# A change to a kernel

A Trainium2 kernel in Tile. Each change is traced through the code before it is run; then its result is given, and at the end why.

## The inputs

From the reference program:

~~~python
D_MODEL = 1024
BATCH = 1
SEQ = 256
DEPTH = 2
N_HEADS_A = 8
HEAD_DIM_A = 64
KV_LATENT = 256
IDX_HEADS = 8
IDX_DIM = 64
TOPK_MAX = 256
Q_BLOCK = 128
SSM_D_INNER = 1024
SSM_HEADS = 16
SSM_HEAD_DIM = SSM_D_INNER // SSM_HEADS
SSM_GROUPS = 2
SSM_STATE = 128
SSM_CONV = 4
SSM_CHUNK = 128
SC_WIDTH = D_MODEL
SC_CONV = 3
D_FF = -(-8 * D_MODEL // (3 * 256)) * 256
EPS = 1e-6
A_SIZES = (N_HEADS_A * HEAD_DIM_A, KV_LATENT, IDX_HEADS * IDX_DIM, IDX_DIM, IDX_HEADS)
B_SIZES = (SSM_D_INNER, SSM_D_INNER + 2 * SSM_GROUPS * SSM_STATE, SSM_HEADS)
D_IN_EVEN = sum(A_SIZES) + sum(B_SIZES)
D_OUT_EVEN = N_HEADS_A * HEAD_DIM_A + SSM_D_INNER
DEPTH_2 = 1
HEAD_DIM = 64
FOX_HEADS = 8
SWA_HEADS = 8
SWA_KV_HEADS = 2
SWA_GROUP = SWA_HEADS // SWA_KV_HEADS
WINDOW = 128
ROPE_THETA = 10000.0
N_GROUPS = 8
EXPERTS_PER_GROUP = 8
N_EXPERTS = N_GROUPS * EXPERTS_PER_GROUP
TOP_K = 2
D_EXPERT = D_MODEL // 2
MOE_BLOCK = 128
FOX_W = FOX_HEADS * HEAD_DIM
N_IN = sum(IN_SPLITS)
def setup_inputs(seed=0):
    out = dict(first_inputs(seed))
    for name, value in second_inputs(seed + 1).items():
        if name != "x":
            out[name + "_2"] = value
    return out
def setup_inputs(seed=0):
    import zlib
    import numpy as np
    out = dict(_drawn_inputs(seed))
    spreads = {}
    factors = {'l0_kv_norm': 5.283,
     'l1_ffn_norm': 3.944,
     'b_gate_2': 8.0,
     'attn_sinks_2': 5.156,
     'b_group_2': 8.0,
     'b_expert_2': 7.894,
     'l0_conv_b': 2.671,
     'l0_ssm_norm': 3.369}
    for name, (base, spread) in spreads.items():
        noise = np.random.default_rng([zlib.crc32(name.encode()), seed]).standard_normal(out[name].shape)
        drawn = base * np.exp(spread * noise) if base else spread * noise
        out[name] = __import__('jax').numpy.asarray(drawn.astype(out[name].dtype))
    for name, factor in factors.items():
        out[name] = (out[name] * factor).astype(out[name].dtype)
    return out
~~~

## The kernel

This version passes the check below. Parts that the changes do not touch are left out, as marked.

~~~python
from contextlib import ExitStack
import itertools
import numpy as np
import concourse.bass as bass
import concourse.tile as tile
from concourse import mybir
F32 = mybir.dt.float32
F32R = mybir.dt.float32r
BF16 = mybir.dt.bfloat16
I32 = mybir.dt.int32
AF = mybir.ActivationFunctionType
ALU = mybir.AluOpType
AX = mybir.AxisListType
PSUM = bass.MemoryType.PSUM
P = 128
T = 256
D = 1024
# ... lines 18 to 25 left out
NE = 64
# ... lines 27 to 35 left out
DBANK = "wk"
NLAST = 3
MAGIC = 1.5 * 2.0 ** 23
TWO_PI = (6.28125, 0.0019350051879882812, 2 * np.pi - 6.28125 - 0.0019350051879882812)
KEPT_COLS = [
    ("ident", 128), ("iota4", 128), ("rev", 8), ("g_ffn2", 8), ("g_moe", 8), ("g_fin2", 8), ("brout", 72),
# ... lines 42 to 53 left out
    at, o = {}, 0
    for n, w in cols:
        at[n] = (o, w)
# ... lines 57 to 66 left out
class Turn:
    units = HALVES
    def __init__(self, net, gain, head=None):
        self.net, self.gain = net, gain
# ... lines 71 to 73 left out
        self.ss = net.sm.tile([P, 2], F32, tag="ss", name="ss")
    def part(self, b, cols):
        net, nc = self.net, self.net.nc
        k0, k1 = (c // P for c in cols)
        ps = net.flip(b, range(k0, k1))
# ... lines 79 to 81 left out
        nc.scalar.activation(self.xh[:, ks, dst], xg, AF.Copy)
# ... lines 83 to 85 left out
    def done(self, b):
        self.net.square(self.ss, b)
    def rstd(self):
        return self.net.rstd_of(self.net.sm, self.ss, 2, D, "rstd")
class FinalTurn(Turn):
    def __init__(self, net):
        super().__init__(net, net.gain2)
        self.ss2 = net.sm.tile([P, 2], F32, tag="ss", name="ss2")
    def done(self, b):
        super().done(b)
        x = self.net.x[:, b]
        self.net.nc.vector.tensor_tensor(x, x, self.net.fn, op=ALU.mult)
        self.net.square(self.ss2, b)
class Routing:
# ... lines 100 to 102 left out
    def __init__(self, net):
        self.net, mp = net, net.moe
# ... lines 105 to 107 left out
        net.keys = mp.tile([P, 2, 2], F32, name="keys")
        self.rstd = mp.tile([P, 2], F32, name="rstd3")
        self.ss = mp.tile([P, 2], F32, name="ss3")
        self.lg = mp.tile([P, 2, 72], F32, name="lg")
        self.xT = [mp.tile([P, KT, P], F32, tag="xe", name="xT3", bufs=2) for _ in range(2)]
        self.ps, self.rest = {}, {}
    def part(self, b, cols):
        net, nc = self.net, self.net.nc
        k0, k1 = (c // P for c in cols)
        ps = net.flip(b, range(k0, k1))
# ... lines 118 to 121 left out
    def use(self, b, cols):
        net, nc = self.net, self.net.nc
        if not cols[0]:
            self.ps[b] = net.wk()
        for k in range(cols[0] // P, cols[1] // P):
            self.last = nc.tensor.matmul(self.ps[b][:, :72], self.xT[b][:, k], self.wr[:, k],
# ... lines 128 to 131 left out
    def done(self, b):
        net, nc = self.net, self.net.nc
        net.square(self.ss, b)
        rstd = net.rstd_of(net.moe, self.ss[:, b:b + 1], 1, D, self.rstd[:, b:b + 1])
# ... lines 136 to 141 left out
    def rows(self, b, cols):
        net, nc = self.net, self.net.nc
        c0, c1 = cols
        x = net.x[:, b, c0:c1].rearrange("p (q j) -> p j q", j=8)
        if b:
            rest = self.xT[0][:, c0 // P:c1 // P].rearrange("p k t -> p (k t)")
# ... lines 148 to 150 left out
        g = net.xg[b][0][:, :, c0 // 8:c1 // 8]
        nc.scalar.activation(g, x, AF.Copy)
        nc.vector.tensor_tensor(rest, x, g, op=ALU.subtract)
    def rows2(self, b, cols):
        nc, rest = self.net.nc, self.rest[b, cols]
        g = [t[:, :, cols[0] // 8:cols[1] // 8] for t in self.net.xg[b]]
        nc.scalar.activation(g[1], rest, AF.Copy)
        nc.vector.tensor_tensor(g[2], rest, g[1], op=ALU.subtract)
class Net:
# ... lines 160 to 166 left out
    def c(self, name, a=0, b=None):
        cst, (o, w) = next((t, at[name]) for t, at in ((self.kept, KO), (self.cst, DO), (self.cst0, LO)) if name in at)
        return cst[:, o + a:o + (w if b is None else b)]
# ... lines 170 to 172 left out
    def chunk(self, src, n=1024):
# ... lines 174 to 179 left out
        nc.sync.dma_start(raw[:, :n], src)
        hi = self.parts.tile([P, 1024], F32R, tag="whi", name="whi")
        lo = self.parts.tile([P, 1024], F32R, tag="wlo", name="wlo")
        nc.scalar.activation(hi[:, :n], raw[:, :n], AF.Copy)
# ... lines 184 to 187 left out
        mm(ps, sh, mh, start=start, stop=False, **kw)
        mm(ps, sh, ml, start=False, stop=False, **kw)
        mm(ps, sl, mh, start=False, stop=stop, **kw)
    def acc(self):
        return self.psA.tile([P, 512], F32, tag="acc", name="acc")
    def wk(self):
        return self.psB.tile([P, 512], F32, tag="wk", name="wk")
    def btype(self, srcs, xh, xl, first=None, ps=None):
        ps = self.acc() if ps is None else ps
# ... lines 197 to 222 left out
    def row_of(self, cols, dst):
        n = len(cols)
        ps = self.wk()
        for i, col in enumerate(cols):
            self.nc.tensor.matmul(ps[:, i * P:(i + 1) * P], col.to_broadcast([P, P]), self.c("ident"),
                                  start=True, stop=True)
        self.nc.scalar.copy(dst, ps[:, :n * P])
    def out_chunk(self, src, accs, yh, yl, kt, first):
        hi, lo = self.chunk(src)
# ... lines 232 to 236 left out
    def residual(self, accs, b, cols, scale=None):
        nc, (c0, c1) = self.nc, cols
        xs, acc = self.x[:, b, c0:c1], accs[b][c0 // 512][:, c0 % 512:c0 % 512 + c1 - c0]
        if scale is None:
            nc.vector.tensor_tensor(xs, acc, xs, op=ALU.add)
        else:
            nc.vector.scalar_tensor_tensor(xs, acc, scale[:, b:b + 1], xs, op0=ALU.mult, op1=ALU.add)
    def out_last(self, srcs, ys, accs, first, turn, scale=None, loaded=None):
        parts = [self.chunk(src) for src in srcs]
# ... lines 246 to 248 left out
        for b in range(2):
            for cols in units[b]:
                half, n, sl = cols[0] // 512, 0, slice(*cols)
                for (hi, lo), (yh, yl, kt) in zip(parts, ys):
                    self.mm3(accs[b][half][:, cols[0] - 512 * half:cols[1] - 512 * half],
                             yh[:, kt, b * P:b * P + P], yl[:, kt, b * P:b * P + P],
                             hi[:, sl], lo[:, sl], first and n == 0, n == len(ys) - 1,
                             skip_group_check=cols[0] % 512 > 0)
                    n += 1
                if not b:
                    self.residual(accs, b, cols, scale)
# ... lines 260 to 266 left out
        for cols in units[1]:
            with self.tc.high_priority(offset=HURRY):
                self.residual(accs, 1, cols, scale)
# ... lines 270 to 275 left out
    def square(self, ss, b):
        junk = self.xt.tile([P, D], BF16, tag="xg", name="junk", bufs=2)
        self.nc.scalar.activation(junk, self.x[:, b], AF.Square, accum_out=ss[:, b:b + 1])
    def flip(self, b, ks):
        ps = self.wk()
        for i, k in enumerate(ks):
            self.nc.tensor.transpose(ps[:, i * P:i * P + P], self.x[:, b, k * P:k * P + P], self.c("ident"))
# ... lines 283 to 289 left out
        nc.vector.tensor_tensor(rest, ps, b[0], op=ALU.subtract)
# ... lines 291 to 300 left out
    def head_pairs(self, q4):
        return [([4 * q4 + par, 4 * q4 + 2 + par], slice(par * 64, par * 64 + 64),
                 self.wk().rearrange("p (h s) -> p h s", h=2)) for par in range(2)]
    def attend(self, pool, b, qT, kT, v, vcol, mask, oh, ol, bias=None, sinks=None):
# ... lines 305 to 307 left out
        def scores(q4):
            pairs = self.head_pairs(q4)
            for _, _, ps in pairs:
                nc.tensor.matmul(ps[:, :, :ns], self.negI, mask[:, None, :ns].to_broadcast([P, 2, ns]),
                                 start=True, stop=False)
            if bias is not None:
                for hs, _, ps in pairs:
# ... lines 315 to 321 left out
        def softmax(hs, rows, ps):
# ... lines 323 to 329 left out
            for j in range(2):
                nc.scalar.activation(pt[:, j, :ns], ps[:, j, :ns], AF.Exp, bias=mx[:, 1, j:j + 1], scale=0.125,
                                     accum_out=mx[:, 2, j:j + 1])
# ... lines 333 to 340 left out
        def values(pairs):
            pTs = []
            for hs, rows, pt in pairs:
                tp = self.wk()
                for j in range(2):
                    for s in range(nb):
                        i = j * nb + s
                        nc.tensor.transpose(tp[:, i * P:i * P + P], pt[:, j, s * P:s * P + P], self.c("ident"))
# ... lines 349 to 351 left out
            for j in range(2):
                for s in range(nb):
                    for (hs, rows, _), pT in zip(pairs, pTs):
# ... lines 355 to 358 left out
        oT = self.wk()
# ... lines 360 to 363 left out
        nc.scalar.activation(oh[:, :4, dst], o3, AF.Copy)
        nc.vector.tensor_tensor(ol[:, :4, dst], o3, oh[:, :4, dst].bitcast(F32), op=ALU.subtract)
    def begin(self, ctx, dense):
# ... lines 367 to 374 left out
        self.sm = dense.enter_context(tc.tile_pool(name="small", bufs=2))
# ... lines 376 to 380 left out
    def load_consts(self, op):
# ... lines 382 to 386 left out
        nc.vector.tensor_scalar(self.negI, self.c("ident"), -BIG, None, op0=ALU.mult)
# ... lines 388 to 390 left out
        for n, _ in KEPT16:
# ... lines 392 to 394 left out
    def layer0(self, turn):
        tc, nc, d = self.tc, self.nc, self.d
        with ExitStack() as ctx:
# ... lines 398 to 405 left out
            nc.scalar.activation(warm, self.mhalf, AF.Copy)
            idle = op.tile([P, 256], BF16, name="idle")
            nc.vector.memset(idle, 0.0)
            self.busy(idle, NWARM, idle[:, :P])
            g0 = []
            for q in range(4):
# ... lines 412 to 416 left out
                for k in range(2 * q, 2 * q + 2):
                    g, src = ga[:, k:k + 1], xr[:, (k % 4) * T:(k % 4) * T + T]
                    nc.scalar.activation(xh[:, k], src, AF.Copy, scale=g)
                    nc.vector.scalar_tensor_tensor(xl[:, k], src, g, xh[:, k].bitcast(F32),
# ... lines 421 to 426 left out
            ss = self.sm.tile([P, 2], F32, tag="ss", name="ss")
            self.square(ss, 0)
            junk = self.xt.tile([P, D], BF16, tag="xg", name="junk", bufs=2)
            nc.vector.scalar_tensor_tensor(junk, self.x[:, 1], 1.0, self.x[:, 1], op0=ALU.mult, op1=ALU.mult,
                                           accum_out=ss[:, 1:2])
            rstd = self.rstd_of(self.sm, ss, 2, D, "rstd")
# ... lines 433 to 446 left out
            with tc.tile_pool(name="dsa", bufs=1) as dp:
# ... lines 448 to 463 left out
                for b in range(2):
                    r = rstd[:, b:b + 1]
                    nc.scalar.activation(ckv[:, b], accs[b][:, :256], AF.Copy, scale=r)
# ... lines 467 to 470 left out
                    junk = self.xt.tile([P, D], BF16, tag="xg", name="junk", bufs=2)
                    nc.scalar.activation(junk[:, :256], ckv[:, b], AF.Square, accum_out=ssk[:, b:b + 1])
# ... lines 473 to 475 left out
                ps = self.wk()
                for b in range(2):
                    nc.vector.tensor_scalar(ckv[:, b], ckv[:, b], rk[:, b:b + 1], None, op0=ALU.mult)
                for c in range(2):
                    for b in range(2):
                        nc.tensor.transpose(ps[:, c * T + b * P:c * T + b * P + P], ckv[:, b, c * P:c * P + P],
                                            self.c("ident"))
# ... lines 483 to 486 left out
                wkv = [self.ring.tile([P, 1024], F32, tag="raw", name="wukv") for _ in range(2)]
# ... lines 488 to 492 left out
                for h2 in range(2):
                    ps = self.wk()
# ... lines 495 to 500 left out
                for b in range(2):
                    ps = self.wk()
# ... lines 503 to 517 left out
                for b in range(2):
# ... lines 519 to 522 left out
                    for q4 in range(2):
# ... lines 524 to 528 left out
                        for hs, _, ps in pairs:
# ... lines 530 to 538 left out
                for _ in range(TOPK // 8):
# ... lines 540 to 555 left out
    def steps(self, op, dtr, dt, a, eb):
# ... lines 557 to 565 left out
        ps = self.wk()
# ... lines 567 to 573 left out
        ps = self.wk()
# ... lines 575 to 580 left out
    def mamba_in(self, xh, xl, rb2, xs, zs, bc, cb, eb):
        nc, d, cv = self.nc, self.d, self.cv
        above4 = self.m_above[:, None, :].to_broadcast([P, 4, P])
        def conv(i):
# ... lines 585 to 590 left out
            for m in range(2):
                ct = {4: 8, 5: 10}.get(i, (i - 6) * 2) + m
                w = [self.c("convw", ct * 4 + j, ct * 4 + j + 1) for j in range(4)]
                nc.scalar.activation(ca[:, m], xp[:, m, 0:T], AF.Copy, scale=w[0])
# ... lines 595 to 598 left out
        def cbt(g):
            ps = self.acc() if DBANK == "acc" else self.wk()
# ... lines 601 to 609 left out
        def decays(q):
            for i, (l, eo, masked) in enumerate(((0, 0, True), (1, 2, False), (1, 1, True))):
                ps = self.acc() if q < 2 and DBANK == "acc" else self.wk()
# ... lines 613 to 625 left out
    def mamba(self, ctx, xs, zs, cb, dt, decays, yah, yal, turn):
        tc, nc, d, cv = self.tc, self.nc, self.d, self.cv
        mp = ctx.enter_context(tc.tile_pool(name="mam", bufs=1))
# ... lines 629 to 631 left out
        for g in range(2):
            for b in range(2):
                ps = self.wk()
                for i in range(4):
                    nc.tensor.transpose(ps[:, i * P:i * P + P], xs[:, g * 4 + i, b * P:b * P + P], self.c("ident"))
# ... lines 637 to 642 left out
        ss = mp.tile([P, 4], F32, name="ssg")
        def scan(q):
# ... lines 645 to 658 left out
            nc.scalar.activation(sq, y, AF.Square)
            for i in range(2):
                ct = 2 * q + i
                g = self.c("ssmn", ct, ct + 1)
                nc.scalar.activation(yh[:, ct], y[:, i], AF.Copy, scale=g)
# ... lines 664 to 666 left out
        def group(g):
            sq = [scan(2 * g), scan(2 * g + 1)]
            ps = self.wk()
# ... lines 670 to 673 left out
            nc.scalar.copy(ss[:, 2 * g:2 * g + 2], ps[:, :2])
            return self.rstd_of(mp, ss[:, 2 * g:2 * g + 2], 2, 512, f"rg{g}")
        def project(c0, uh, ul, k0, scale, turn=None):
            accs = [[self.acc(), self.acc()] for _ in range(2)]
            turn = turn and turn()
            self.out_last([d["l0_out"][2 * c0 + c] for c in range(4)], [(uh, ul, k0 + c) for c in range(4)], accs,
                          True, turn, scale)
# ... lines 681 to 688 left out
    def log1p_exp_neg_abs(self, pool, out, x, t):
# ... lines 690 to 692 left out
        nc.scalar.activation(e, t, AF.Exp, scale=-1.0)
# ... lines 694 to 708 left out
    def ffn_head(self, w):
        def head(turn):
            turn.parts = [self.chunk(self.d[w + "_gu"][c]) for c in range(4)]
            turn.ps0 = self.wk()
# ... lines 713 to 715 left out
    def ffn(self, turn, w, nxt):
        tc, nc, d = self.tc, self.nc, self.d
        with tc.tile_pool(name="ffn", bufs=2) as fp:
            rstd = turn.rstd()
            accs = [[self.acc(), self.acc()] for _ in range(2)]
            ps = [turn.ps0, self.wk()]
# ... lines 722 to 725 left out
            for b in range(2):
                s = fp.tile([P, 2, T], F32, tag="s", name="s")
                nc.scalar.activation(s[:, 0], ps[b][:, :256], AF.Silu, scale=rstd[:, b:b + 1])
                nc.vector.tensor_tensor(h[:, b], ps[b][:, 256:], s[:, 0], op=ALU.mult)
            def split(h):
                hh = fp.tile([P, 2, T], F32R, tag="hh", name="hh")
                hl = fp.tile([P, 2, T], F32R, tag="hl", name="hl")
                nc.scalar.activation(hh, h, AF.Copy)
                nc.vector.tensor_tensor(hl, h, hh.bitcast(F32), op=ALU.subtract)
                return hh, hl
            def flip(h):
                ps = self.wk()
                for m in range(2):
                    for b in range(2):
                        nc.tensor.transpose(ps[:, m * T + b * P:m * T + b * P + P], h[:, b, m * P:m * P + P],
                                            self.c("ident"))
                return split(ps.rearrange("p (m t) -> p m t", m=2))
            def up(i):
                src = d[w + "_gu_b"]
                s = fp.tile([P, 2, T], F32, tag="s", name="s")
                h = fp.tile([P, 2, T], F32, tag="h", name="h")
                self.btype2(s, src[4 * i:4 * i + 2], turn.xx, self.wk)
                nc.vector.tensor_tensor(s, s, rb2, op=ALU.mult)
                nc.scalar.activation(s, s, AF.Silu)
                self.btype2(h, src[4 * i + 2:4 * i + 4], turn.xx, self.wk)
# ... lines 751 to 754 left out
            else:
                self.fn = fp.tile([P, D], F32, name="fn", bufs=1)
                nc.sync.dma_start(self.fn, d["final_norm"].partition_broadcast(P))
# ... lines 758 to 765 left out
            last = step(new)
            ys = [(hh, hl, 0), (hh, hl, 1), (*last, 0), (*last, 1)]
# ... lines 768 to 770 left out
    def layer1(self, turn, nxt):
        tc, nc, d = self.tc, self.nc, self.d
        with tc.tile_pool(name="l1", bufs=2) as lp:
# ... lines 774 to 780 left out
            for i in range(4):
# ... lines 782 to 789 left out
                for m in range(2):
                    ct = 2 * i + m
                    w = [self.c("c1w", ct * 3 + j, ct * 3 + j + 1) for j in range(3)]
                    nc.scalar.activation(cv[:, m], u[:, m, 0:T], AF.Copy, scale=w[0])
# ... lines 794 to 800 left out
                nc.scalar.activation(yh[:, 2 * i:2 * i + 2], y, AF.Copy)
                nc.vector.tensor_tensor(yl[:, 2 * i:2 * i + 2], y, yh[:, 2 * i:2 * i + 2].bitcast(F32),
                                        op=ALU.subtract)
            accs = [[self.acc(), self.acc()] for _ in range(2)]
# ... lines 805 to 809 left out
    def angles(self, pool):
# ... lines 811 to 815 left out
        cs = self.cpool.tile([P, 2, 2, 32], F32, name="cs")
# ... lines 817 to 826 left out
        nc.vector.tensor_scalar(cs[:, 1], ang, lim, -lim, op0=ALU.min, op1=ALU.max)
        nc.vector.tensor_scalar(n, ang, np.pi / 2, -2 * np.pi, op0=ALU.is_gt, op1=ALU.mult)
        nc.vector.scalar_tensor_tensor(ang, ang, np.pi / 2, n, op0=ALU.add, op1=ALU.add)
        nc.vector.tensor_scalar(cs[:, 0], ang, lim, -lim, op0=ALU.min, op1=ALU.max)
        nc.scalar.activation(cs, cs, AF.Sin)
        self.cs = cs
# ... lines 833 to 842 left out
    def mixer(self, turn):
        tc, nc, d = self.tc, self.nc, self.d
        gates_pool = tc.tile_pool(name="b2", bufs=1)
        with gates_pool as gp:
# ... lines 847 to 849 left out
            with tc.tile_pool(name="att2", bufs=1) as ap:
                xh, xl = turn.xh, turn.xl
                r1, ss = turn.rstd(), turn.ss2
                rr = self.sm.tile([P, 2], F32, tag="rr", name="rr")
                nc.vector.tensor_tensor(rr, r1, r1, op=ALU.mult)
                nc.vector.tensor_tensor(ss, ss, rr, op=ALU.mult)
                r2 = self.rstd_of(self.sm, ss, 2, D, "r2")
# ... lines 857 to 863 left out
                for b in range(2):
# ... lines 865 to 867 left out
                    nc.scalar.activation(qk[:, b, 512:], ps[b][:, 8:136], AF.Copy, scale=r)
                    nc.scalar.activation(vs[:, b], ps[b][:, 136:264], AF.Copy, scale=r)
# ... lines 870 to 877 left out
                ps = self.wk()
# ... lines 879 to 887 left out
                for b in range(2):
                    nc.scalar.activation(qk[:, b, :512], ps[b], AF.Copy, scale=rr[:, b:b + 1])
# ... lines 890 to 893 left out
                    co, si = (self.cs[:, i, b, None, :].to_broadcast([P, 10, 32]) for i in range(2))
# ... lines 895 to 900 left out
                    tp = self.wk()
                    for i in range(4):
                        nc.tensor.transpose(tp[:, i * P:i * P + P], ro[:, i * P:i * P + P], self.c("ident"))
                    nc.scalar.copy(qsT[:, :, b * P:b * P + P], tp.rearrange("p (a t) -> p a t", a=4))
                    tp = self.wk()
                    for i in range(2):
                        for par in range(2):
                            nc.tensor.matmul(tp[par * 64:par * 64 + 64, i * P:i * P + P],
                                             ro[:, 512 + i * 64:576 + i * 64], self.c("ident"), start=True, stop=True)
# ... lines 910 to 921 left out
                for b in range(2):
                    nc.scalar.activation(vf[:, b], ps[b], AF.Copy, scale=rr[:, b:b + 1])
# ... lines 924 to 929 left out
            for b in range(2):
                nc.scalar.activation(self.x[:, b], self.x[:, b], AF.Copy, scale=r1[:, b:b + 1])
# ... lines 932 to 946 left out
            for i in range(2):
                for s in range(2):
                    if i == 0 and s == 1:
                        self.slot(NMID - 1, mid[NMID - 1])
                    for j in range(2):
                        hi, lo = self.chunk(d["b2_proj"][4 * s + 2 * i + j])
                        h3, l3 = (t.rearrange("p (k n) -> p k n", k=4) for t in (hi, lo))
                        ps = self.wk()
                        for m in range(2):
                            c0 = m * P
                            for k in range(4):
                                self.mm3(ps[:, m * T:m * T + T], h3[:, k, c0:c0 + P], l3[:, k, c0:c0 + P],
# ... lines 959 to 961 left out
                for j in range(2):
# ... lines 963 to 965 left out
                    nc.scalar.activation(mh[:, sl], g, AF.Copy)
                    nc.vector.tensor_tensor(ml[:, sl], g, mh[:, sl].bitcast(F32), op=ALU.subtract)
        accs = [[self.acc(), self.acc()] for _ in range(2)]
# ... lines 969 to 972 left out
        last = range(8 - NLAST, 8)
        self.out_last([d["b2_out"][c] for c in last], [(mh, ml, c) for c in last], accs, False, turn,
# ... lines 975 to 977 left out
    def slot(self, i, t=None):
# ... lines 979 to 981 left out
        e, w = divmod(i, 3)
        parts = 4 if i == 3 * NE - 1 else 1
        n = 4096 // parts
        for c in range(parts):
            self.nc.sync.dma_start(t[:, c * n:c * n + n], self.d["wx"][e, w, :, c * n:c * n + n])
        self.pieces[i] = t
    def open_moe(self):
        self.moe = self.outer.enter_context(self.tc.tile_pool(name="moe", bufs=1, side="right", reuse_waits="tile"))
        self.wr = self.moe.tile([P, KT, 72], F32, name="wr")
        self.nc.sync.dma_start(self.wr, self.d["w_rout"])
    def late_slots(self):
        self.open_slots("mid2", range(NMID, NRING))
        self.slot(NRING, self.ringslot)
        self.rows0 = self.outer.enter_context(
            self.tc.tile_pool(name="rows0", bufs=1, side="right", reuse_waits="tile"))
# ... lines 997 to 1003 left out
        tiles = {}
# ... lines 1005 to 1015 left out
    def route(self, rp, lg):
# ... lines 1017 to 1032 left out
        self.busy(self.x[:, 0, :256], 2, top.rearrange("p b j -> p (b j)"))
# ... lines 1034 to 1039 left out
        eb = rp.tile([P, 2, NE], BF16, name="eb")
# ... lines 1041 to 1044 left out
        rk = rp.tile([P, 2, NE], F32, name="rk")
        ps = self.wk()
        nc.tensor.matmul(ps[:, :NE], self.c16("stri"), eb[:, 0], start=True, stop=True)
        nc.tensor.matmul(ps[:, NE:2 * NE], self.c16("ones"), eb[:, 0], start=True, stop=False)
        self.ranked = nc.tensor.matmul(ps[:, NE:2 * NE], self.c16("stri"), eb[:, 1], start=False, stop=True)
        nc.vector.scalar_tensor_tensor(rk, ps[:, :2 * NE].rearrange("p (b e) -> p b e", b=2), 1.0, eb,
# ... lines 1051 to 1054 left out
    def gates(self, rp):
# ... lines 1056 to 1061 left out
        for b in range(2):
            nc.scalar.activation(eg[:, b], lg[:, b, :8], AF.Exp, bias=ng[:, b:b + 1], accum_out=sg[:, b:b + 1])
# ... lines 1064 to 1084 left out
        es = [rp.tile([P, 2, NE], F32, name=f"e{i}") for i in range(2)]
# ... lines 1086 to 1088 left out
        gt = rp.tile([P, 2, NE], F32, name="gt")
# ... lines 1090 to 1095 left out
        ps = self.wk()
        for b in range(2):
            nc.tensor.matmul(ps[:NE, 0:1], eb[:, b], self.c16("ones", 0, 1), start=b == 0, stop=b == 1)
        thr = rp.tile([NE, 7], F32, name="thr")
        more = rp.tile([NE, 1], F32, name="more")
        more16 = rp.tile([NE, 1], BF16, name="more16")
        nc.vector.tensor_scalar(thr, self.c("iota4", 0, 7)[:NE], 32.0, None, op0=ALU.mult)
        nc.vector.tensor_scalar(thr, thr, ps[:NE, 0:1], 0.0, op0=ALU.is_lt, op1=ALU.add, accum_out=more)
        nc.vector.tensor_copy(more16, more)
        ps = self.wk()
        mb = more16.to_broadcast([NE, P])
        nc.tensor.matmul(ps[:, :NE], mb, self.c16("stri")[:NE, :NE], start=True, stop=True)
        nc.tensor.matmul(ps[:, NE:2 * NE], mb, self.c16("tri")[:NE, :NE], start=True, stop=True)
        self.ends = rp.tile([P, NE], F32, name="ends")
        nc.vector.tensor_copy(self.ends, ps[:, NE:2 * NE])
        key = rp.tile([P, 2, NE], F32, name="key")
        kv = rp.tile([P, 2, NE], F32, name="kv")
        nc.vector.scalar_tensor_tensor(key, ps[:, None, :NE].to_broadcast([P, 2, NE]), 32.0, self.rk,
# ... lines 1114 to 1120 left out
        nc.vector.tensor_copy(self.nmore, self.ends[0:1, NE - 1:NE])
    def gather(self, dest, sel, n):
        nc = self.nc
        per = 512 // n
        for j0 in range(0, 8, per):
            ps = self.wk()
# ... lines 1127 to 1136 left out
        self.rs3 = pool.tile([P, 2, 3], BF16, name="rs3")
        rest = pool.tile([P, 2], F32, name="rs_rest")
        nc.vector.tensor_copy(self.rs3[:, :, 0], rstd)
        nc.vector.tensor_tensor(rest, rstd, self.rs3[:, :, 0], op=ALU.subtract)
        nc.vector.tensor_copy(self.rs3[:, :, 1], rest)
        nc.vector.tensor_tensor(self.rs3[:, :, 2], rest, self.rs3[:, :, 1], op=ALU.subtract)
    def factors(self, sel, n):
        nc = self.nc
        ps = self.wk()
        for e in range(n):
            for b in range(2):
                for c in range(4):
                    nc.tensor.matmul(ps[32 * c:32 * c + 32, 3 * e:3 * e + 3], sel[:, b, 32 * e:32 * e + 32],
                                     self.rs3[:, b], start=b == 0, stop=b == 1, tile_position=(0, 32 * c))
        rs = self.moe2.tile([P, 4], F32, tag="rs", name="rs", bufs=3)[:, :n]
        nc.vector.tensor_reduce(rs, ps[:, :3 * n].rearrange("p (e i) -> p e i", i=3), axis=AX.X, op=ALU.add)
        return rs
    def activate(self, pool, ps, rs):
        nc = self.nc
        a = pool.tile([P, 256], F32, tag="a", name="a", bufs=2)
        nc.scalar.activation(a, ps[:, :256], AF.Copy, scale=rs)
        pt = self.wk()
        for hf in range(2):
            nc.tensor.transpose(pt[:, hf * P:hf * P + P], a[:, hf * P:hf * P + P], self.c("ident"))
        p5 = pt[:, :256].rearrange("p (f g n) -> p f g n", f=2, g=2)
        sl = pool.tile([P, 2, 64], F32, tag="sl", name="sl", bufs=2)
        nc.scalar.activation(sl, p5[:, :, 0], AF.Silu)
        h = pool.tile([P, 2, 64], F32, tag="h", name="h", bufs=2)
        nc.vector.tensor_tensor(h, p5[:, :, 1], sl, op=ALU.mult)
        return h
    def spread(self, pool, dg):
        nc = self.nc
        ps = self.wk()
        for b in range(2):
            nc.tensor.transpose(ps[:, b * P:b * P + P], dg[:, b], self.c("ident"))
# ... lines 1172 to 1181 stand in the diff
                if busy and c % 2:
                    self.busy(y, busy)
    def sel(self, e, n):
        sel = self.moe2.tile([P, 2, P], BF16, tag="sel", name="sel", bufs=2)[:, :, :32 * n]
        i32 = self.c("iota4", 0, 32)
        for b in range(2):
            self.nc.vector.tensor_tensor(sel[:, b].rearrange("p (e s) -> p e s", e=n),
                                         i32[:, None, :].to_broadcast([P, n, 32]),
                                         self.rk[:, b, e:e + n, None].to_broadcast([P, n, 32]), op=ALU.is_equal)
        return sel
    def experts(self):
        tc, nc, d = self.tc, self.nc, self.d
        mp = self.moe2
        rs, h1 = {}, {}
        def gather(e, n, xe):
            sel = self.sel(e, n)
            self.gather(xe, sel, 32 * n)
            f = self.factors(sel, n)
            rs.update({e + i: f[:, i:i + 1] for i in range(n)})
        def up(e):
            h1[e] = ps = self.wk()
            w13 = [self.pieces.pop(3 * e + w) for w in range(2)]
            for j in range(8):
                for c in range(4):
                    o = (c // 2) * 2048 + (j % 4) * 512 + (c % 2) * 256
                    nc.tensor.matmul(ps[32 * c:32 * c + 32, :256], xe[:, j, e % 4 * 32:e % 4 * 32 + 32],
                                     w13[j // 4][:, o:o + 256], start=j == 0, stop=j == 7,
                                     tile_position=(0, 32 * c))
        for e in range(NE):
            last = e == NE - 1
            if e % 4 == 0:
                xe = self.moe.tile([P, 8, P], F32, tag="xe", name="xe", bufs=2)
                if e:
                    gather(e, 4, xe)
                else:
                    gather(0, 1, xe[:, :, :32])
            if e not in h1:
                up(e)
            if e == 0:
                gather(1, 3, xe[:, :, 32:])
                self.gates(self.rt)
            w2 = self.pieces.pop(3 * e + 2)
            dg = mp.tile([P, 2, P], F32, tag="dg", name="dg", bufs=2)
            for b in range(2):
                nc.vector.tensor_scalar(dg[:, b], self.c("iota4"), self.rk[:, b, e:e + 1], self.gt[:, b, e:e + 1],
                                        op0=ALU.is_equal, op1=ALU.mult)
            h = self.activate(mp, h1[e], rs[e])
            if e == 0:
                up(1)
            if e == NE - 2:
                self.busy(h.rearrange("p f n -> p (f n)"), 8)
            if last:
                self.finish(mp, h, w2, dg, fn)
                break
            ps = self.wk()
            for k in range(4):
                for c in range(4):
                    self.down(ps, h, w2, k, c)
            y = mp.tile([P, 256], F32, tag="y", name="y", bufs=2)
            nc.vector.tensor_copy(y, ps[:, :256])
            dT = self.spread(mp, dg)
            self.combine(y, dT, busy=e == NE - 2)
            for i2 in range(3 * e, 3 * e + 3):
                if i2 + NSLOT < 3 * NE:
                    self.slot(i2 + NSLOT)
            if e == NE // 2 - 1:
                self.further(mp)
            if e == NE - 3:
                s = (3 * NE - NSLOT) % NSLOT
                fn = self.slots[s].tile([P, 4096], F32, tag=f"w{s}", name="fn2")[:, :D]
                for half in range(2):
                    g = self.c("g_fin2", 4 * half, 4 * half + 4)
                    self.row_of([g[:, k:k + 1] for k in range(4)], fn[:, half * 512:half * 512 + 512])
    def busy(self, rhs, n, lhs=None):
        lhs = self.c("ident") if lhs is None else lhs
        ps = self.wk()[:lhs.shape[-1], :rhs.shape[-1]]
# ... lines 1258 to 1264 stand in the diff
        tc, nc, d = self.tc, self.nc, self.d
        ci = mp.tile([P, 1], F32, name="ci")
        nc.vector.memset(ci, 0.0)
        n = nc.values_load(self.nmore[0:1, 0:1], min_val=0, max_val=16,
                           skip_runtime_bounds_check_because="512 assignments hold at most 15 rounds past the first")
        with tc.If(n > 0), tc.For_i(0, n, 1):
            ne = mp.tile([1, NE], F32, name="ne")
            ef = mp.tile([1, 1], F32, name="ef")
            ei = mp.tile([1, 1], I32, name="ei")
            nc.vector.tensor_scalar(ne, self.ends[0:1], ci[0:1], 0.0, op0=ALU.is_le, op1=ALU.add, accum_out=ef)
            nc.vector.tensor_copy(ei, ef)
            r = nc.sync.value_load(ei[0:1, 0:1], min_val=0, max_val=NE - 1)
            io = mp.tile([P, P], F32, name="io")
            c32 = mp.tile([P, 1], F32, name="c32")
            nc.vector.tensor_scalar(c32, ci, 32.0, None, op0=ALU.mult)
            nc.vector.tensor_scalar(io, self.c("iota4"), c32, None, op0=ALU.add)
            nc.vector.tensor_scalar(ci, ci, 1.0, None, op0=ALU.add)
            sel = mp.tile([P, 2, 32], BF16, name="msel")
            dg = mp.tile([P, 2, P], F32, tag="dg", name="mdg", bufs=2)
            tt = mp.tile([P, P], F32, name="mtt")
            for b in range(2):
                k1, k2 = (self.keys[:, i, b:b + 1] for i in range(2))
                nc.vector.tensor_scalar(sel[:, b], io[:, :32], k1, None, op0=ALU.is_equal)
                nc.vector.scalar_tensor_tensor(sel[:, b], io[:, :32], k2, sel[:, b], op0=ALU.is_equal, op1=ALU.add)
                nc.vector.tensor_scalar(dg[:, b], io, k1, self.pr[:, 0, b:b + 1], op0=ALU.is_equal, op1=ALU.mult)
                nc.vector.tensor_scalar(tt, io, k2, self.pr[:, 1, b:b + 1], op0=ALU.is_equal, op1=ALU.mult)
                nc.vector.tensor_tensor(dg[:, b], dg[:, b], tt, op=ALU.add)
            xe = mp.tile([P, 8, 32], F32, name="mxe")
            self.gather(xe, sel, 32)
            rs = self.factors(sel, 1)
            ps = self.wk()
            for j in range(8):
                for i in range(2):
                    w = mp.tile([P, 512], F32, tag="mw", name="mw")
                    src = d["wx"][bass.ds(r, 1), j // 4].rearrange("e p n -> p (e n)")
                    o = i * 2048 + j % 4 * 512
                    nc.sync.dma_start(w, src[:, o:o + 512])
                    for c in (2 * i, 2 * i + 1):
                        nc.tensor.matmul(ps[32 * c:32 * c + 32, :256], xe[:, j], w[:, c % 2 * 256:c % 2 * 256 + 256],
                                         start=j == 0, stop=j == 7, tile_position=(0, 32 * c))
# ... lines 1305 to 1314 stand in the diff
                                         w[:, c % 2 * 256:c % 2 * 256 + 256], start=k == 0, stop=k == 3,
                                         tile_position=(0, 32 * c))
            y = mp.tile([P, 256], F32, tag="y", name="y", bufs=2)
            nc.vector.tensor_copy(y, ps[:, :256])
# ... lines 1319 to 1367 stand in the diff
        net.outer = ctx
        with ExitStack() as dense:
            net.begin(ctx, dense)
            net.xt = dense.enter_context(tc.tile_pool(name="xt", bufs=1))
            with ExitStack() as bufs2:
                net.xt = bufs2.enter_context(tc.tile_pool(name="xt", bufs=1))
                with ExitStack() as accs:
                    net.psA = accs.enter_context(tc.tile_pool(name="psA", bufs=4, space=PSUM))
                    with ExitStack() as bufs:
                        net.ring = bufs.enter_context(tc.tile_pool(name="ring", bufs=6))
                        net.parts = bufs.enter_context(tc.tile_pool(name="parts", bufs=6))
                        turn = net.layer0(lambda: Turn(net, net.c("g_ffn0"), net.ffn_head("l0")))
                        net.dump("x1", net.x)
                        turn = net.ffn(turn, "l0", lambda: Turn(net, net.c("g_c1")))
                        net.dump("x1f", net.x)
                        turn = net.layer1(turn, lambda: Turn(net, net.c("g_ffn1"), net.ffn_head("l1")))
                        net.dump("x1c", net.x)
                        turn = net.ffn(turn, "l1", lambda: FinalTurn(net))
                    net.pieces, net.slots = {}, {}
                    net.parts = bufs2.enter_context(tc.tile_pool(name="parts2", bufs=3, reuse_waits="tile"))
                    net.open_slots("early", range(NEARLY))
                    net.ringslot = net.open_slots("ringslot", [NRING], False)[NRING]
                    net.turns = itertools.cycle(range(4))
                    rt = net.mixer(turn)
                psR = ctx.enter_context(tc.tile_pool(name="psR", bufs=1, space=PSUM))
                net.res = [psR.tile([P, 512], F32, name=f"res{c}") for c in range(4)]
            net.open_slots("late1", range(NMID2, NLATE1))
            net.rt = ctx.enter_context(tc.tile_pool(name="rt", bufs=1, side="right", reuse_waits="tile"))
            net.route(net.rt, rt.lg)
            net.row_tiles(net.rt, 1, range(1, 3))
            with tc.issue_after(net.routed.ins):
                for cols in rt.units[1]:
                    rt.rows2(1, cols)
                net.split_rstd(net.rt, rt.rstd)
            for c in range(4):
                with tc.issue_after(net.ranked.ins if c == 3 else rt.last.ins):
                    tc.nc.tensor.matmul(net.res[c].rearrange("p (b n) -> p b n", b=2), net.c("ident"),
                                        net.x[:, :, 256 * c:256 * c + 256], start=True, stop=False,
                                        skip_group_check=True)
        net.open_slots("late", range(NLATE1, NSLOT))
        net.moe2 = ctx.enter_context(tc.tile_pool(name="moe2", bufs=1, side="right", reuse_waits="tile"))
        net.experts()
def b_tiles(w):
    n = w.shape[1] // P
    return np.ascontiguousarray(w.reshape(KT, P, n, P).transpose(2, 1, 0, 3).reshape(n, P, 1024))
def a_tiles(w, m=512):
    n = w.shape[1] // m
    return np.ascontiguousarray(w.reshape(4, 2, P, n, m).transpose(3, 0, 2, 1, 4).reshape(4 * n, P, 2 * m))
def o_tiles(w):
    return np.ascontiguousarray(w.reshape(-1, P, 1024))
def kcols(g):
    return g.reshape(-1, P).T
def rep(v):
    return np.broadcast_to(v.reshape(1, -1), (P, v.size))
def layouts(i):
    f = np.float32
    d = {}
    d["x"] = np.ascontiguousarray(i["x"].reshape(2, P, D).transpose(1, 0, 2))
    d["xT"] = np.ascontiguousarray(i["x"].reshape(T, KT, P).transpose(2, 1, 0).reshape(P, KT * T))
    r = np.arange(P)
    k, l = r[:, None], r[None, :]
    half = np.arange(32, dtype=f)
    z = np.zeros((P, P), f)
    cst = {
        "ident": np.eye(P, dtype=f), "tri": (k <= l).astype(f), "stri": (k < l).astype(f),
        "ones": np.ones((P, P), f),
        "noncausal": np.concatenate([z, (l > k).astype(f)], 1),
        "above": (l < k).astype(f),
        "swaprev": np.concatenate([(l <= k).astype(f), (l > k).astype(f)], 1),
        "rev": rep(np.arange(8, 0, -1, dtype=f)), "iota4": rep(np.tile(np.arange(1, 33, dtype=f), 4)),
        "g_fin2": kcols(i["final_norm_2"]), "invf": rep(f(10000.0) ** (-half * f(2.0) / f(64))),
        "kvn": kcols(i["l0_kv_norm"]),
        "convw": i["l0_conv_w"].reshape(4, 12, P).transpose(2, 1, 0).reshape(P, 48),
        "convb": kcols(i["l0_conv_b"]), "ssmn": kcols(i["l0_ssm_norm"]),
        "dch": kcols(np.repeat(i["l0_D"], 64)),
        "g_ffn0": kcols(i["l0_ffn_norm"]), "g_c1": kcols(i["l1_conv_norm"]),
        "c1w": i["l1_conv_w"].reshape(3, 8, P).transpose(2, 1, 0).reshape(P, 24),
        "g_ffn1": kcols(i["l1_ffn_norm"]), "g_attn2": kcols(i["attn_norm_2"][0]),
        "g_final": kcols(i["final_norm"]), "bgate": kcols(i["b_gate_2"][0].reshape(-1)),
        "g_ffn2": kcols(i["ffn_norm_2"][0]), "g_moe": i["ffn_norm_2"][0].reshape(P, 8),
# ... lines 1448 to 1453 left out
    for name, cols in (("kept", KEPT_COLS), ("cst", DENSE_COLS), ("cst0", L0_COLS)):
        d[name] = np.ascontiguousarray(np.concatenate([cst[n].reshape(P, w) for n, w in cols], 1), dtype=f)
    d["g_attn0"] = np.ascontiguousarray(kcols(i["l0_attn_norm"]))
    w = i["l0_in_w"]
    q, ckv, iq, ik, iw, zz, xx, bm, dt = np.split(w, np.cumsum([512, 256, 512, 64, 8, 1024, 1024, 512]), 1)
    g0 = np.concatenate([ckv, iw, dt, ik, ik], 1)
    d["l0_g0"] = a_tiles(g0, NG0)
    d["l0_b"] = np.concatenate([b_tiles(t) for t in (iq, q, bm, xx, zz)], 0)
    d["w_ukv"] = np.ascontiguousarray(np.stack(
        [i["l0_w_uk"].transpose(2, 0, 1).reshape(2, P, 512), i["l0_w_uv"].transpose(1, 0, 2).reshape(2, P, 512)]
    ).transpose(2, 0, 1, 3).reshape(P, 2048))
    d["l0_out"] = o_tiles(i["l0_out_w"])
    for n in ("l0", "l1"):
        gu = np.concatenate([i[n + "_w_gate"].reshape(D, NSTEP, 256), i[n + "_w_up"].reshape(D, NSTEP, 256)], 2)
        d[n + "_gu"], d[n + "_gu_b"] = a_tiles(gu[:, 0]), b_tiles(gu[:, 1:].reshape(D, -1))
        d[n + "_down"] = o_tiles(i[n + "_w_down"])
    d["l1_in"] = b_tiles(i["l1_in_w"])
    d["l1_out"] = o_tiles(i["l1_out_w"])
    d["final_norm"] = i["final_norm"]
    d["pos"] = np.ascontiguousarray(i["positions_2"].reshape(2, P).T)
    qf, kf, vf, fl, qs, ks, vs, gl = np.split(i["w_in_2"][0], np.cumsum([512, 512, 512, 8, 512, 128, 128]), 1)
    fks = np.concatenate([fl, ks, vs], 1)
    d["b2_fks"] = a_tiles(fks, 264)
    d["b2_qs"], d["b2_v"] = a_tiles(qs), a_tiles(vf)
    d["b2_qk"] = np.concatenate([b_tiles(qf), b_tiles(kf)], 0)
    d["b2_gl"] = b_tiles(gl)
    d["b2_proj"] = np.concatenate(
        [np.ascontiguousarray(i[n][0].reshape(4, P, 4, 256).transpose(2, 1, 0, 3).reshape(4, P, 1024))
         for n in ("w_proj_fox_2", "w_proj_swa_2")], 0)
    d["b2_out"] = o_tiles(i["w_out_2"][0])
    wr = np.concatenate([i["w_group_2"][0], i["w_expert_2"][0]], 1)
    d["w_rout"] = np.ascontiguousarray(wr.reshape(KT, P, 72).transpose(1, 0, 2))
    wx = d["wx"] = np.empty((NE, 3, P, 4096), f)
    for w in range(2):
# ... lines 1488 to 1494 stand in the diff
    from concourse.bass_utils import run_bass_kernel_spmd
    arrays = layouts({n: np.asarray(a) for n, a in inputs.items()})
    nc = bacc.Bacc("TRN2", target_bir_lowering=False, num_devices=1, dynamic_dma_scratch_size=1024)
    d = {n: nc.dram_tensor(f"in_{n}", a.shape, mybir.dt.from_np(a.dtype), kind="ExternalInput").ap()
         for n, a in arrays.items()}
    out = nc.dram_tensor("out_y", (T, D), F32, kind="ExternalOutput").ap()
    with tile.TileContext(nc) as tc:
        build(tc, d, out)
    r = run_bass_kernel_spmd(nc, [{f"in_{n}": np.ascontiguousarray(a) for n, a in arrays.items()}], core_ids=[0])
    return r.results[0]["out_y"].reshape(1, T, D)
~~~

## The check

Each version is built for the chip and then run in the instruction-level simulator with its race detector on. The run must end, and the outputs must be finite and agree with the reference within bounds. A version can fail by a data race, a semaphore race, a deadlock, NaN or inf, wrong values, a read of memory that it has not written, or a refusal by the build. The simulator fills memory that was never written with NaN and refuses most reads of bytes that still belong to an earlier tile. Tile gives a tile its slot at its first write; tiles of one tag take their slots in the order in which the code first writes them, while other ready work may be reordered; a deadlock over slots is found when the kernel is built. The race detector takes semaphore waits and drains, with what follows from them, as order. Queue order serves between TensorE's matmuls and transposes, except in the row-tile case below; on another engine it does not order a compute instruction's write after an earlier compute instruction's read, whatever the distance. It also counts as data races, when nothing orders them, two engines on one PSUM bank and 32-partition quadrant, reads included; two matmuls from different row tiles of one tiling mode into one bank and quadrant; and two Pool instructions in which different Q7 cores both read or both write the same 16 partitions, the cores being counted from each operand's start partition. A wait on an engine's compute instruction covers its earlier compute instructions. Most reads of SBUF or PSUM bytes last written under another tensor's name are refused, padding included.

## Change 1, to the kernel above

~~~diff
--- before.py
+++ after.py
@@ -1172,10 +1172,10 @@
         dT = pool.tile([P, T], F32, tag="dT", name="dT", bufs=2)
         nc.scalar.copy(dT, ps[:, :T])
         return dT
-    def combine(self, y, dT, cs=range(4), last=False, busy=0):
-        nc = self.nc
-        for b in range(2):
-            for c in cs:
+    def combine(self, y, dT, last=False, busy=0):
+        nc = self.nc
+        for b in range(2):
+            for c in range(4):
                 r = slice(32 * c, 32 * c + 32)
                 nc.tensor.matmul(self.res[c][:, b * 256:b * 256 + 256], dT[r, b * P:b * P + P], y[r], start=False,
                                  stop=last and b == 1, tile_position=(32 * c, 0), skip_group_check=True)
@@ -1258,7 +1258,7 @@
         for _ in range(n):
             self.nc.tensor.matmul(ps, lhs, rhs, start=True, stop=True)
     def down(self, ps, h, w2, k, c):
-        o = c * 1024 + k * 256
+        o = k * 1024 + c * 256
         self.nc.tensor.matmul(ps[32 * c:32 * c + 32, :256], h[:, k % 2, (k // 2) * 32:(k // 2) * 32 + 32],
                               w2[:, o:o + 256], start=k == 0, stop=k == 3, tile_position=(0, 32 * c))
     def further(self, mp):
@@ -1305,10 +1305,11 @@
             h = self.activate(mp, ps, rs)
             ps = self.wk()
             for k in range(4):
-                src = d["wx"][bass.ds(r, 1), 2].rearrange("e p (c k n) -> p (e c) k n", c=4, k=4)
+                src = d["wx"][bass.ds(r, 1), 2].rearrange("e p n -> p (e n)")
                 for i in range(2):
                     w = mp.tile([P, 512], F32, tag="mw", name="mw")
-                    nc.sync.dma_start(w.rearrange("p (c n) -> p c n", c=2), src[:, 2 * i:2 * i + 2, k])
+                    o = k * 1024 + i * 512
+                    nc.sync.dma_start(w, src[:, o:o + 512])
                     for c in (2 * i, 2 * i + 1):
                         nc.tensor.matmul(ps[32 * c:32 * c + 32, :256],
                                          h[:, k % 2, (k // 2) * 32:(k // 2) * 32 + 32],
@@ -1319,49 +1320,35 @@
             self.combine(y, self.spread(mp, dg))
     def finish(self, mp, h, w2, dg, fn):
         nc = self.nc
-        fn = fn.rearrange("p (c n) -> p c n", c=4)
-        os = [self.moe.tile([P, 4, 256], F32, tag="xe", name="o", bufs=2) for _ in range(2)]
         ss = mp.tile([P, 2, 4], F32, name="ssf")
         s2 = mp.tile([P, 2], F32, name="s2f")
+        os = [self.moe.tile([P, 4, 256], F32, tag="xe", name="o", bufs=2) for _ in range(2)]
+        fn = fn.rearrange("p (c n) -> p c n", c=4)
+        dT = self.spread(mp, dg)
+        ps = self.wk()
+        for k in range(4):
+            for c in range(4):
+                self.down(ps, h, w2, k, c)
         y = mp.tile([P, 256], F32, tag="y", name="y", bufs=2)
-        dT = self.spread(mp, dg)
-        res = [[self.res[c][:, b * 256:b * 256 + 256] for b in range(2)] for c in range(4)]
-        def down(c0, c1):
-            ps = self.wk()
-            for k in range(4):
-                for c in range(c0, c1):
-                    self.down(ps, h, w2, k, c)
-            nc.vector.tensor_copy(y[32 * c0:32 * c1], ps[32 * c0:32 * c1, :256])
-        def add(c0, c1):
-            self.combine(y, dT, range(c0, c1), True)
-            for c in range(c0, c1):
-                for b in range(2):
-                    junk = mp.tile([P, 256], BF16, tag="junkf", name="junkf", bufs=2)
-                    nc.scalar.activation(junk, res[c][b], AF.Square, accum_out=ss[:, b, c:c + 1])
-                if c < 3:
-                    for b in range(2):
-                        nc.vector.tensor_tensor(os[b][:, c], res[c][b], fn[:, c], op=ALU.mult)
-        down(0, 3)
-        down(3, 4)
-        add(0, 3)
-        add(3, 4)
+        nc.vector.tensor_copy(y, ps[:, :256])
+        self.combine(y, dT, True)
+        for c in range(4):
+            c2 = (c + 2) % 4
+            for b in range(2):
+                junk = mp.tile([P, 256], BF16, tag="junkf", name="junkf", bufs=2)
+                nc.scalar.activation(junk, self.res[c][:, b * 256:b * 256 + 256], AF.Square,
+                                     accum_out=ss[:, b, c:c + 1])
+                nc.vector.tensor_tensor(os[b][:, c2], self.res[c2][:, b * 256:b * 256 + 256], fn[:, c2], op=ALU.mult)
         nc.vector.tensor_reduce(s2, ss, axis=AX.X, op=ALU.add)
         r = self.rstd_of(mp, s2, 2, D, "rf")
-        def scale(b, c0, c1):
-            o = os[b][:, c0:c1]
-            if b:
-                nc.scalar.activation(o, o, AF.Copy, scale=r[:, 1:2])
-            else:
-                nc.vector.tensor_scalar(o, o, r[:, 0:1], None, op0=ALU.mult)
-        for c0 in (0, 2):
+        for c in (0, 2):
             for b in range(2):
-                if c0:
-                    scale(b, 2, 3)
-                    nc.vector.scalar_tensor_tensor(os[b][:, 3], res[3][b], r[:, b:b + 1], fn[:, 3],
-                                                   op0=ALU.mult, op1=ALU.mult)
+                o = os[b][:, c:c + 2].rearrange("p c n -> p (c n)")
+                if b:
+                    nc.scalar.activation(o, o, AF.Copy, scale=r[:, 1:2])
                 else:
-                    scale(b, 0, 2)
-                nc.sync.dma_start(self.out[b * P:b * P + P, 256 * c0:256 * c0 + 512], os[b][:, c0:c0 + 2].rearrange("p c n -> p (c n)"))
+                    nc.vector.tensor_scalar(o, o, r[:, 0:1], None, op0=ALU.mult)
+                (nc.scalar if b else nc.sync).dma_start(self.out[b * P:b * P + P, 256 * c:256 * c + 512], o)
 def build(tc, d, out, dbg=None):
     net = Net(tc, d, out, dbg)
     with ExitStack() as ctx:
@@ -1488,7 +1475,7 @@
         for k, n in enumerate(("w1_2", "w3_2")):
             rows = i[n][0].reshape(NE, P, 8, 512)[:, :, 4 * w:4 * w + 4]
             wx[:, w, :, 2048 * k:2048 * k + 2048] = rows.reshape(NE, P, 2048)
-    wx[:, 2] = i["w2_2"][0].reshape(NE, 4, P, 4, 256).transpose(0, 2, 3, 1, 4).reshape(NE, P, 4096)
+    wx[:, 2] = i["w2_2"][0].reshape(NE, 4, P, 1024).transpose(0, 2, 1, 3).reshape(NE, P, 4096)
     return d
 def kernel(**inputs):
     import concourse.bacc as bacc
~~~

### Trace

1. The hunks in order.
- `combine` loses `cs` and always loops `c in range(4)`; touches `res[c]`, `dT`, `y`.
- `down`: the `w2` offset becomes `k * 1024 + c * 256`.
- `further`: the w2 source becomes flat, and the DMA into tag `mw` reads `o = k * 1024 + i * 512`, 512 wide.
- `finish`: one `wk` tile for all four column tiles, one copy to `y`, one `combine`; Square on `res[c]` and multiply on `res[c2]` interleaved; the `c < 3` special case goes; the `b = 1` stores move to `nc.scalar`.
- `layouts`: `wx[:, 2]` goes from order (c, k, n) to (k, 1024 columns).

2. Layout against `down`. Old: reshape (NE, k, P, c, 256), transpose (0,2,3,1,4) gives (e, p, c, k, n), offset c*1024 + k*256. New: (NE, k, P, 1024) transposed to (e, p, k, 1024), so row k*128+p, column c*256+n lies at k*1024 + c*256 + n. Does `down` fetch the same element? k=0,c=0: 0; k=1,c=2: 1536, column 512 of block 1; k=3,c=3: 3840 to 4096, the end of the tile. All three agree.

3. `further`. k=0,i=0: 0 to 512, read as c=0 (`w[:, 0:256]`) and c=1 (`w[:, 256:512]`). k=2,i=1: 2560 to 3072, c=2 at 2048+512, c=3 at 2048+768. k=3,i=1: 3584 to 4096, in bounds. The form `rearrange("e p n -> p (e n)")` has e of size 1, so the source is [128, 4096] with a contiguous last dim and a [128, 512] destination of equal dtype. Values are those of step 2.

4. The last slot. `slot` splits piece `3 * NE - 1` = 191 into 4 DMAs of 1024 columns. Each part now holds one k instead of one c. Is a part read before it lands? Each `down` matmul reads a range of tile `t` that a traced `dma_start` wrote, and Tile sets a wait for that read-after-write; the four parts cover 0 to 4096. The k-outer loop consumes them in issue order.

5. The down matmuls in `finish`. `ps[32*c:32*c+32, :256]`, `start=k == 0`, `tile_position=(0, 32*c)`: four column tiles, four quadrants of one bank. The Trainium skill, page "PSUM — Partial Sum Buffer", says a first matmul clears bits only for the quadrants it writes, and that column tiles may share a bank. k=0 starts c=0..3, each in its own quadrant; k=3 stops each. All 128 partitions × 256 columns are written before `tensor_copy(y, ps[:, :256])`. `wk` use falls from three tiles (spread, two downs) to two, and the spread tile is freed by `nc.scalar.copy(dT, ...)`, which needs only the transposes.

6. `combine(y, dT, True)`. The third positional is now `last`; the other calls are `combine(y, dT, busy=...)` and `combine(y, spread)`, both still valid. Row tile (32c, 0) writes `res[c]`; the four tiles are named `res0`..`res3`, [128, 512] fp32, 2048 bytes, a bank each. Do two row tiles meet in one bank? Per bank the writes are b=0 then b=1 from the same row tile c, with `stop` on b=1. The old sequence per bank was b=0, b=1 as well; only the interleaving across banks changes: b=0 c=0..3, then b=1 c=0..3. `dT` is written by `spread` above, `y` by the copy. `busy=0` skips the extra matmuls. No bank sees two row tiles from `combine`.

7. The interleaved PSUM reads. ScalarE order: res0 b0, res0 b1, res1, res2, res3. VectorE order: res2 b0, res2 b1, res3, res0, res1. Both engines read every bank, and reads count. Are they ordered? No data passes between the Square and the multiply. The same PSUM page warns that a ScalarE read with a VectorE read of one bank and quadrant collides even on disjoint columns. Tile's bank tracker serializes any same-bank pair of two engines within one tensor, and each `res[c]` is one tensor in one bank. c=0: ScalarE res0, VectorE res2. c=1: res1, res3. c=2: ScalarE res2 waits on the VectorE reads of c=0; VectorE res0 waits on the ScalarE reads of c=0. c=3 waits likewise on c=1. Every edge points back in trace order, so no cycle forms. The first reader of each bank also waits on its b=1 matmul by the same tracker, even when it reads columns 0 to 256.

8. `junkf`, bufs=2: eight writes on ScalarE in trace order, alternating two slots, never read; each tile is released after its one write, so trip 3 takes the slot of trip 1. The output is bf16 in SBUF with an fp32 `accum_out`, the instruction form being unchanged. `ss[:, b, c]` is filled for b=0,1 and c=0..3, all 8 columns, before `tensor_reduce`.

9. `os`, tag `xe`, bufs=2, 4096 bytes per partition each. Slots come at first write: `os[0][:, 2]`, then `os[1][:, 2]`, at c=0. The earlier holders are the `xe` of e=56 and of e=60; the last reader is `up(63)`, which precedes `h` and so `combine`. Both slots can be released without anything from `finish`. c2 runs 2, 3, 0, 1, so all four column blocks of both tiles are written. The multiply takes one PSUM input and one SBUF input, all from partition 0, legal on VectorE. `fn` is written by `row_of` at e=61, columns 0 to 1024, under `fn2`.

10. Values. Each block is res × fn, then × r. Old block 3 was (res × r) × fn; the new order differs by an fp32 rounding only. `r` is built from squares of unscaled `res` over 4 × 256 = 1024 = D columns. The body of `rstd_of` is left out; its call is unchanged.

11. Scale and store. c=0: `os[b][:, 0:2]` flattened is 512 contiguous columns, stored to `out` columns 0 to 512; c=2: 512 to 1024. Rows b*128 to b*128+128. Four disjoint blocks cover [256, 1024]. For b=1 the in-place `activation` and `nc.scalar.dma_start` sit next to each other on one queue. Can the DMA read before the scaling lands? Queue order would not serve, but Tile traces the write of `o` and the DMA's read and sets the semaphore wait. The Trainium skill, page "DMA: Bandwidth & Descriptors", lists ACT as a hardware descriptor queue for plain copies, with SP and ACT the allowed pair; this copy is fp32 to fp32, no cast. The second `activation` (c=2) touches columns 512 to 1024, apart from what the c=0 DMA reads. The ScalarE scaling of `os[1]` waits on the VectorE multiplies by read-after-write.

12. Removed waits. `down(0,3)`, `down(3,4)`, `add` and `scale` held no manual edges; their order came from tile accesses, which are traced afresh. No tile is added, so space does not grow.

13. Weighing. Layout and both readers agree, every read has a writer, and slots release without a cycle. The riskiest new access is the crossed ScalarE and VectorE reading of `res[c]` and `res[c2]`, closed by `psR.tile([P, 512], F32, name=f"res{c}")`, one tensor per bank under Tile's same-bank serialization. Next is the ScalarE-issued store, closed by the traced dependency on `o`. The version is expected to pass.

Verdict before the run: it passes the check (chance of passing: 88 in 100).

### Result

The version passed the check. It also gave the right result on a Trainium2 chip.

## Why change 1 passed

A near version failed with a data race:

~~~text
PsumBankConflict: PSUM bank conflict (core 0): PE WRITE(res10_8197) and the earlier PE WRITE(res10_8197) both use PSUM bank 6, partitions 0-31, and nothing orders them: the earlier instruction is PE instruction #5150 and engine PE is only synchronized with PE instructions through #5145. PSUM collision: two Tensor Engine matmuls from different row tiles (stationary operands at SBUF partitions 64 and 0, tiling mode 32x128) write the same PSUM bank quadrant (partitions 0-127 and 0-127) without ordering. The PE array runs different row tiles of one tiling mode concurrently; on trn2 this is NRT error 1004 (PSUM_COLLISION) at 4 or more fp32 columns per matmul and silently wrong sums at 1-2 columns [cut]
~~~

From that version to this one (the hunks that bear on the fault; 3 others are left out):

~~~diff
--- before.py
+++ after.py
@@ -1175,10 +1175,9 @@
     def combine(self, y, dT, last=False, busy=0):
         nc = self.nc
-        for i in range(2):
+        for b in range(2):
             for c in range(4):
-                b = (c // 2 + i) % 2
                 r = slice(32 * c, 32 * c + 32)
-                nc.tensor.matmul(self.res[b][c % 2][:, c // 2], dT[r, b * P:b * P + P], y[r], start=False,
-                                 stop=last and i == 1, tile_position=(32 * c, 0), skip_group_check=True)
+                nc.tensor.matmul(self.res[c][:, b * 256:b * 256 + 256], dT[r, b * P:b * P + P], y[r], start=False,
+                                 stop=last and b == 1, tile_position=(32 * c, 0), skip_group_check=True)
                 if busy and c % 2:
                     self.busy(y, busy)
@@ -1381,5 +1378,5 @@
                     rt = net.mixer(turn)
                 psR = ctx.enter_context(tc.tile_pool(name="psR", bufs=1, space=PSUM))
-                net.res = [[psR.tile([P, 2, 256], F32, name=f"res{b}{q}") for q in range(2)] for b in range(2)]
+                net.res = [psR.tile([P, 512], F32, name=f"res{c}") for c in range(4)]
             net.open_slots("late1", range(NMID2, NLATE1))
             net.rt = ctx.enter_context(tc.tile_pool(name="rt", bufs=1, side="right", reuse_waits="tile"))
~~~

The riskiest place is `combine`, which now issues all four row tiles back to back in `finish` (`tile_position=(32 * c, 0)`, c = 0 to 3). The deciding rule stands in the message and in the Trainium skill, page "PSUM — Partial Sum Buffer", and the two agree: matmuls from different row tiles of one tiling mode may not write one bank and quadrant unordered, and TensorE queue order does not cover them.

The line that keeps it right is `net.res = [psR.tile([P, 512], F32, name=f"res{c}") for c in range(4)]`. Each tile is 512 fp32, one bank, and from `combine` `self.res[c]` receives row tile c alone, for both b.

The near version wrote `self.res[b][c % 2][:, c // 2]` with `b = (c // 2 + i) % 2`. Tile `res10` has b = 1 and c % 2 = 0. It is written at i = 0, c = 2 (partition 64) and at i = 1, c = 0 (partition 0), two matmuls later. That matches the message: `res10_8197`, stationary operands at partitions 64 and 0. Which call of `combine` held #5150 is not named. Different halves of the bank give no protection, since both outputs span partitions 0-127.

The crossed ScalarE and VectorE reads of `res` also raised no race in this version's run.

The trace in hindsight. The forecast was right. Step 6 decided it: "No bank sees two row tiles", tied to one bank per `res[c]`, which is what the near version broke. No false step was found. Step 13 ranked the crossed reads of step 7 as riskiest; the near version failed at `combine` instead, though the same `psR.tile` line closes both. Step 6's `busy=0` remark and step 9's "columns 0 to 1024" recount correctly. Step 10 rested on the left-out body of `rstd_of`, and said so. The build settles step 9, with no slot deadlock, and the simulator run settles steps 7 and 11: no bank race, no unordered store. The chip run gave right values.

To carry over. When matmuls with different row values in `tile_position` accumulate into PSUM, list for each PSUM tile which row tiles write it. Two row tiles of one tiling mode sharing a bank and quadrant conflict even on disjoint columns, so each needs its own tile or quadrant, or an explicit order.
